# A change to a kernel

A Trainium2 kernel in Tile. Each change is traced through the code before it is run; then its result is given, and at the end why.

## The reference

~~~python
import math
import jax, jax.numpy as jnp
from jax import lax
import numpy as np
D_MODEL = 1024
BATCH = 1
SEQ = 1024
DEPTH = 2
CHUNK = 64
MEM_LEN = 256
N_MIXERS = 2
N_A = (DEPTH + 1) // 2
N_B = DEPTH // 2
D_LRU = D_MODEL // 2
LRU_BLOCKS = 8
LRU_BLK = D_LRU // LRU_BLOCKS
CONV_WIDTH = 4
LRU_C = 8.0
FOX_HEADS = 8
FOX_HD = 64
FOX_WIDTH = FOX_HEADS * FOX_HD
Q_BLOCK = 128
XA_HEADS = 4
XA_HD = 128
XA_WIDTH = XA_HEADS * XA_HD
D_FF = 4 * D_MODEL
EPS = 1e-6
NEG_INF = -1e30
kernel_name = "hybrid_rglru_fox_memxattn_trunk"
def rms_norm(x, g):
    xf = x.astype(jnp.float32)
    y = xf * lax.rsqrt(jnp.mean(xf * xf, axis=-1, keepdims=True) + EPS)
    return (y * g.astype(jnp.float32)).astype(x.dtype)
def _lin_combine(left, right):
    a1, b1 = left
    a2, b2 = right
    return a1 * a2, a2 * b1 + b2
def rglru_group(h, w_in, conv_w, conv_b, w_r, b_r, w_i, b_i, lam):
    B, S, _ = h.shape
    proj = h @ w_in
    u, gate, xq = jnp.split(proj, [D_LRU, 2 * D_LRU], axis=-1)
    u = lax.conv_general_dilated(
        u, conv_w[:, None, :].astype(u.dtype), window_strides=(1,),
        padding=[(CONV_WIDTH - 1, 0)], dimension_numbers=("NWC", "WIO", "NWC"),
        feature_group_count=D_LRU) + conv_b
    ub = u.reshape(B, S, LRU_BLOCKS, LRU_BLK)
    r = jax.nn.sigmoid(jnp.einsum("bsnc,ncd->bsnd", ub, w_r).reshape(B, S, D_LRU) + b_r)
    i = jax.nn.sigmoid(jnp.einsum("bsnc,ncd->bsnd", ub, w_i).reshape(B, S, D_LRU) + b_i)
    log_a = -LRU_C * r.astype(jnp.float32) * jax.nn.softplus(-lam.astype(jnp.float32))
    a = jnp.exp(log_a)
    b = jnp.sqrt(-jnp.expm1(2.0 * log_a)) * (i.astype(jnp.float32) * u.astype(jnp.float32))
    _, hs = lax.associative_scan(_lin_combine, (a, b), axis=1)
    y = hs.astype(h.dtype) * jax.nn.gelu(gate, approximate=True)
    return y, xq
def fox_group(h, w_in, b_f, q_gain, k_gain):
    B, S, _ = h.shape
    n_qb = S // Q_BLOCK
    proj = h @ w_in
    q, k, v, f_logit, xq = jnp.split(
        proj, [FOX_WIDTH, 2 * FOX_WIDTH, 3 * FOX_WIDTH, 3 * FOX_WIDTH + FOX_HEADS], axis=-1)
    q = rms_norm(q.reshape(B, S, FOX_HEADS, FOX_HD), q_gain)
    k = rms_norm(k.reshape(B, S, FOX_HEADS, FOX_HD), k_gain)
    v = v.reshape(B, S, FOX_HEADS, FOX_HD)
    log_f = jax.nn.log_sigmoid(f_logit.astype(jnp.float32) + b_f.astype(jnp.float32))
    c = jnp.cumsum(log_f, axis=1).transpose(0, 2, 1)
    kh = k.transpose(0, 2, 1, 3)
    vh = v.transpose(0, 2, 1, 3)
    q_blocks = q.reshape(B, n_qb, Q_BLOCK, FOX_HEADS, FOX_HD).transpose(1, 0, 3, 2, 4)
    c_blocks = c.reshape(B, FOX_HEADS, n_qb, Q_BLOCK).transpose(2, 0, 1, 3)
    q_pos = jnp.arange(S, dtype=jnp.int32).reshape(n_qb, Q_BLOCK)
    k_pos = jnp.arange(S, dtype=jnp.int32)
    scale = 1.0 / math.sqrt(FOX_HD)
    def one_block(args):
        qb, cb, pos = args
        s = jnp.einsum("bhqd,bhkd->bhqk", qb, kh).astype(jnp.float32) * scale
        s = s + cb[..., :, None] - c[:, :, None, :]
        s = jnp.where(pos[:, None] >= k_pos[None, :], s, NEG_INF)
        p = jax.nn.softmax(s, axis=-1)
        return jnp.einsum("bhqk,bhkd->bhqd", p.astype(vh.dtype), vh)
    o = lax.map(one_block, (q_blocks, c_blocks, q_pos))
    o = o.transpose(1, 0, 3, 2, 4).reshape(B, S, FOX_WIDTH)
    return o, xq
def memory_group(xq, mem, g_mem, w_kv, q_gain, k_gain):
    B, S, _ = xq.shape
    M = mem.shape[1]
    kv = rms_norm(mem, g_mem) @ w_kv
    k, v = jnp.split(kv, [XA_WIDTH], axis=-1)
    q = rms_norm(xq.reshape(B, S, XA_HEADS, XA_HD), q_gain)
    k = rms_norm(k.reshape(B, M, XA_HEADS, XA_HD), k_gain)
    v = v.reshape(B, M, XA_HEADS, XA_HD)
    s = jnp.einsum("bshd,bmhd->bhsm", q, k).astype(jnp.float32) * (1.0 / math.sqrt(XA_HD))
    p = jax.nn.softmax(s, axis=-1)
    o = jnp.einsum("bhsm,bmhd->bshd", p.astype(v.dtype), v)
    return o.reshape(B, S, XA_WIDTH)
def sqrelu_mlp(h, w1, w2):
    return jnp.square(jax.nn.relu(h @ w1)) @ w2
def setup_inputs(seed: int = 0) -> dict:
    key = jax.random.key(seed)
    ks = jax.random.split(key, 32)
    f32 = jnp.float32
    def nrm(k, shape, fan_in):
        return jax.random.normal(k, shape, f32) * (fan_in ** -0.5)
    def gain(k, shape):
        return 1.0 + 0.05 * jax.random.normal(k, shape, f32)
    def small(k, shape):
        return 0.02 * jax.random.normal(k, shape, f32)
    x = jax.random.normal(ks[0], (BATCH, SEQ, D_MODEL), f32)
    mem = jax.random.normal(ks[1], (BATCH, MEM_LEN, D_MODEL), f32)
    a_c = jax.random.uniform(ks[2], (N_A, D_LRU), f32, 0.9, 0.999)
    s_lam = a_c ** (1.0 / LRU_C)
    lru_lambda = jnp.log(s_lam) - jnp.log1p(-s_lam)
    return {
        "x": x,
        "mem": mem,
        "norm_mix": gain(ks[3], (DEPTH, D_MODEL)),
        "norm_mem": gain(ks[4], (DEPTH, D_MODEL)),
        "w_mem_kv": nrm(ks[5], (DEPTH, D_MODEL, 2 * XA_WIDTH), D_MODEL),
        "xa_q_gain": gain(ks[6], (DEPTH, XA_HD)),
        "xa_k_gain": gain(ks[7], (DEPTH, XA_HD)),
        "w_out": nrm(ks[8], (DEPTH, D_LRU + XA_WIDTH, D_MODEL), D_LRU + XA_WIDTH),
        "norm_mlp": gain(ks[9], (DEPTH, D_MODEL)),
        "w_mlp_in": nrm(ks[10], (DEPTH, D_MODEL, D_FF), D_MODEL),
        "w_mlp_out": nrm(ks[11], (DEPTH, D_FF, D_MODEL), D_FF),
        "w_in_a": nrm(ks[12], (N_A, D_MODEL, 2 * D_LRU + XA_WIDTH), D_MODEL),
        "conv_w": nrm(ks[13], (N_A, CONV_WIDTH, D_LRU), CONV_WIDTH),
        "conv_b": small(ks[14], (N_A, D_LRU)),
        "w_rgate": nrm(ks[15], (N_A, LRU_BLOCKS, LRU_BLK, LRU_BLK), LRU_BLK),
        "b_rgate": small(ks[16], (N_A, D_LRU)),
        "w_igate": nrm(ks[17], (N_A, LRU_BLOCKS, LRU_BLK, LRU_BLK), LRU_BLK),
        "b_igate": small(ks[18], (N_A, D_LRU)),
        "lru_lambda": lru_lambda,
        "w_in_b": nrm(ks[19], (N_B, D_MODEL, 3 * FOX_WIDTH + FOX_HEADS + XA_WIDTH), D_MODEL),
        "b_forget": jax.random.uniform(ks[20], (N_B, FOX_HEADS), f32, 1.0, 6.0),
        "fox_q_gain": gain(ks[21], (N_B, FOX_HD)),
        "fox_k_gain": gain(ks[22], (N_B, FOX_HD)),
    }
def reference(x, mem, norm_mix, norm_mem, w_mem_kv, xa_q_gain, xa_k_gain, w_out,
              norm_mlp, w_mlp_in, w_mlp_out, w_in_a, conv_w, conv_b, w_rgate, b_rgate,
              w_igate, b_igate, lru_lambda, w_in_b, b_forget, fox_q_gain, fox_k_gain):
    for layer in range(DEPTH):
        h = rms_norm(x, norm_mix[layer])
        j = layer // N_MIXERS
        if layer % N_MIXERS == 0:
            y_mix, xq = rglru_group(h, w_in_a[j], conv_w[j], conv_b[j], w_rgate[j], b_rgate[j],
                                    w_igate[j], b_igate[j], lru_lambda[j])
        else:
            y_mix, xq = fox_group(h, w_in_b[j], b_forget[j], fox_q_gain[j], fox_k_gain[j])
        y_mem = memory_group(xq, mem, norm_mem[layer], w_mem_kv[layer],
                             xa_q_gain[layer], xa_k_gain[layer])
        x = x + jnp.concatenate([y_mix, y_mem], axis=-1) @ w_out[layer]
        x = x + sqrelu_mlp(rms_norm(x, norm_mlp[layer]), w_mlp_in[layer], w_mlp_out[layer])
    return x
_drawn_inputs = setup_inputs
def setup_inputs(seed=0):
    import zlib
    import numpy as np
    out = dict(_drawn_inputs(seed))
    spreads = {}
    factors = {'norm_mem': 8.0,
     'xa_q_gain': 8.0,
     'xa_k_gain': 8.0,
     'b_rgate': 34.062,
     'b_igate': 29.835,
     'fox_q_gain': 22.446,
     'fox_k_gain': 22.699}
    for name, (base, spread) in spreads.items():
        noise = np.random.default_rng([zlib.crc32(name.encode()), seed]).standard_normal(out[name].shape)
        drawn = base * np.exp(spread * noise) if base else spread * noise
        out[name] = __import__('jax').numpy.asarray(drawn.astype(out[name].dtype))
    for name, factor in factors.items():
        out[name] = (out[name] * factor).astype(out[name].dtype)
    return out
~~~

## The kernel

This version passes the check below. Parts that the changes do not touch are left out, as marked.

~~~python
import math
from collections import deque
from contextlib import ExitStack
import concourse.bass as bass
import concourse.tile as tile
from concourse import mybir
from concourse.masks import make_identity
from concourse._compat import with_exitstack
F32 = mybir.dt.float32
F32R = mybir.dt.float32r
I32 = mybir.dt.int32
AF = mybir.ActivationFunctionType
ALU = mybir.AluOpType
AX = mybir.AxisListType
PSUM = bass.MemoryType.PSUM
DRAM = bass.MemoryType.DRAM
P = 128
S = 1024
D = 1024
H = 512
KD = 8
M = 256
DFF = 4096
EPS = 1e-6
# ... lines 25 to 27 left out
MAGIC = 12582912.0
BIG = 3.0e38
GELU_C = math.sqrt(2.0 / math.pi)
PCOLS = {}
def _layout():
    n = 0
    for name, w in (
        ("gmix0", 8), ("gmix1", 8), ("gmem0", 8), ("gmem1", 8), ("gmlp0", 8), ("gmlp1", 8),
        ("xq0", 1), ("xq1", 1), ("xk0", 1), ("xk1", 1), ("conv", 16), ("convb", 4),
        ("br", 4), ("bi", 4), ("lam", 4), ("fq", 1), ("fk", 1), ("bf", 8),
    ):
        PCOLS[name] = (n, w)
        n += w
    return n
NPAR = _layout()
class Slots:
    def __init__(self, tiles):
        self.free_ = deque(tiles)
        self.low = len(tiles)
    def get(self):
        t = self.free_.popleft()
        self.low = min(self.low, len(self.free_))
        return t
    def put(self, *ts):
        for t in ts:
            self.free_.append(t)
def drain(g):
    for _ in g:
        pass
def advance(g, n=1):
    live = True
    for _ in range(n):
        if next(g, StopIteration) is StopIteration:
            live = False
            break
    return live
def weave(main, side, rate):
    acc = 0.0
    for _ in main:
        acc += rate
        k = int(acc)
        acc -= k
        advance(side, k)
def chain(*gs):
    for g in gs:
        yield from g
PRM = {
    "nz": 4,
    "xorder": 0,
    "in_a0": 0.3, "xq0": 0.7, "in_u1": 1.0,
    "in_g1": 1.0, "xq1": 1.0, "op0": 1.0, "op1": 0.3,
    "fp00": 1.0, "mid": 1.2, "fp10": 0.8, "fp11": 1.0, "opx": 0.8, "opl": 0.5,
    "cp_xa0": 0, "cp_xa1": 0, "cp_xb0": 0, "cp_xb1": 0, "cp_f00": 0, "cp_f01": 0, "cp_f10": 0, "cp_f11": 0,
    "cp_kv0": 0, "cp_kv1": 0,
    "pa": (1, 3), "pb0": (), "pb1": (), "pb2": (), "pm0": (), "pm1": (),
}
class Builder:
    NR = 58
    NF = 25
    FW = 515
    PB = {"pj": 2, "s": 2, "pt": 3, "o": 1}
    def __init__(self, ctx, tc, ins, out):
        self.tc, self.nc, self.ins, self.out = tc, tc.nc, ins, out
        nc = self.nc
        cst = ctx.enter_context(tc.tile_pool(name="cst", bufs=1))
        self.sm = ctx.enter_context(tc.tile_pool(name="sm", bufs=2))
        self.ps = ctx.enter_context(tc.tile_pool(name="ps", bufs=1, space=PSUM))
        self.dr = ctx.enter_context(tc.tile_pool(name="dr", bufs=1, space=DRAM))
        self.cst = cst
        self.R = Slots([cst.tile([P, 512], F32R, name=f"r{i}") for i in range(self.NR)])
        self.F = Slots([cst.tile([P, self.FW], F32, name=f"f{i}") for i in range(self.NF)])
        self.wraw = [cst.tile([P, 1056], F32, name=f"wr{i}") for i in range(2)]
        self.whi = [cst.tile([P, 1056], F32R, name=f"wh{i}") for i in range(3)]
        self.wlo = [cst.tile([P, 1056], F32R, name=f"wl{i}") for i in range(3)]
        self.par = cst.tile([P, NPAR], F32, name="par")
        nc.sync.dma_start(self.par, ins["par"])
        self.ident = cst.tile([P, P], F32, name="ident")
        make_identity(nc, self.ident)
        self.ones = cst.tile([P, P], F32, name="ones")
        nc.vector.memset(self.ones, 1.0)
        self.cD = cst.tile([P, 1], F32, name="cD")
        nc.vector.memset(self.cD, 1.0 / D)
        self.grp = None
        self.grp_prev, self.grp_cur = [], []
        self.plan = []
        self.wpos = self.wload = self.wrawn = 0
        self.rs_tok = [None, None]
# ... lines 115 to 117 left out
        self.uid = 0
        self.pool_parts = PRM["pa"]
        self.done = set()
        self.hid = {}
# ... lines 122 to 127 left out
    def nm(self, s):
        self.uid += 1
        return f"{s}_{self.uid}"
    def pc(self, name, i=0, n=1):
        a = PCOLS[name][0] + i
        return self.par[:, a:a + n]
    def psum(self, tag):
        return self.ps.tile([P, 512], F32, tag=tag, bufs=self.PB[tag], name=self.nm("ps" + tag))
    def small(self, n, tag, bufs=2):
        return self.sm.tile([P, n], F32, tag=tag, bufs=bufs, name=self.nm(tag))
    def after(self, later, earlier):
        self.tc.add_manual_dep(
            later.ins, earlier.ins.name,
            mybir.DependencyInfo(mybir.DependencyClass.NoSync, mybir.DependencyReason.DATA),
            reason="order")
    def tab(self, grp, *a, **k):
        i = self.nc.scalar.activation(*a, **k)
        if grp != self.grp:
            self.grp = grp
            self.grp_prev, self.grp_cur = self.grp_cur, []
            for p in self.grp_prev:
                self.after(i, p)
        else:
            self.after(i, self.grp_cur[0])
        self.grp_cur.append(i)
        return i
    def _wbuf(self, i, bufs):
        return bufs[i % len(bufs)][:, :self.plan[i][1]]
    def _wraw(self, upto):
        while self.wrawn < min(len(self.plan), upto):
            i = self.wrawn
            self.nc.sync.dma_start(self._wbuf(i, self.wraw), self.plan[i][0])
            self.wrawn += 1
    def _wsplit(self, upto):
        nc = self.nc
        while self.wload < min(len(self.plan), upto):
            i = self.wload
            self._wraw(i + 1)
            n = self.plan[i][1]
            parts = self.plan[i][2]
            raw, hi, lo = (self._wbuf(i, b) for b in (self.wraw, self.whi, self.wlo))
            for q in range(parts):
                s = slice(q * n // parts, (q + 1) * n // parts)
                nc.scalar.activation(hi[:, s], raw[:, s], AF.Copy)
                eng = nc.gpsimd if q in self.pool_parts else nc.vector
                eng.tensor_tensor(lo[:, s], raw[:, s], hi[:, s].bitcast(F32), ALU.subtract)
            self.wload += 1
            self._wraw(self.wload + 2)
    def wnext(self):
        i = self.wpos
        self.wpos += 1
        self._wsplit(i + 3)
        return self._wbuf(i, self.whi), self._wbuf(i, self.wlo)
    def wpair(self):
        i = self.wpos
        self.wpos += 2
        self._wsplit(i + 3)
        return [(self._wbuf(j, self.whi), self._wbuf(j, self.wlo)) for j in (i, i + 1)]
    def mm(self, out, terms):
        n = len(terms)
        for j, (a, b) in enumerate(terms):
            self.nc.tensor.matmul(out, lhsT=a, rhs=b, start=(j == 0), stop=(j == n - 1))
    def mmq(self, out, terms, q):
        n = len(terms)
        for j, (a, b) in enumerate(terms):
            self.nc.tensor.matmul(out, lhsT=a, rhs=b, start=(j == 0), stop=(j == n - 1))
            if (j + 1) % q == 0 and j + 1 < n:
                yield
    @staticmethod
    def t3(ah, al, bh, bl):
        return [(ah, bh), (ah, bl), (al, bh)]
    def rsqrt(self, v, n, tag):
        nc = self.nc
        y = self.small(n, tag)
        t = self.small(n, tag + "t")
        nc.vector.tensor_scalar(y.bitcast(I32), v.bitcast(I32), -0.5, float(0x5F3759DF), ALU.mult, ALU.add)
        for _ in range(3):
            nc.vector.tensor_tensor(t, y, y, ALU.mult)
            nc.vector.scalar_tensor_tensor(t, t, -0.5, v, ALU.mult, ALU.mult)
            nc.vector.scalar_tensor_tensor(y, t, 1.5, y, ALU.add, ALU.mult)
        return y
    def log1p_exp_negabs(self, z, n, tag):
        nc = self.nc
        V = nc.vector
# ... lines 212 to 237 left out
    def sqacc(self, k, h, xt, eng=None):
        nc = self.nc
        sq = self.F.get()
        nc.scalar.activation(sq[:, :H], xt, AF.Square)
        if k == 0:
            self.ss[h] = sq
        else:
            (eng or nc.gpsimd).tensor_tensor(self.ss[h][:, :H], self.ss[h][:, :H], sq[:, :H], ALU.add)
            self.F.put(sq)
    def split(self, xt, g, n=H):
        hi, lo = self.R.get(), self.R.get()
        self.nc.scalar.activation(hi[:, :n], xt, AF.Copy, scale=g)
        self.nc.vector.scalar_tensor_tensor(lo[:, :n], xt, g, hi[:, :n].bitcast(F32), ALU.mult, ALU.subtract)
        return hi, lo
    def split_sb(self, src, n=H):
        hi, lo = self.R.get(), self.R.get()
        self.nc.scalar.activation(hi[:, :n], src, AF.Copy)
        self.nc.vector.tensor_tensor(lo[:, :n], src, hi[:, :n].bitcast(F32), ALU.subtract)
        return hi, lo
    def norm_fin(self, h, bcast):
        drain(self.norm_fin_g(h, bcast))
    def norm_fin_g(self, h, bcast):
        nc = self.nc
        ss = self.ss[h]
        st = self.psum("o")
        for t in range(4):
            self.mm(st[:, t:t + 1], [(ss[:, t * P:(t + 1) * P], self.cD)])
        self.vx[h] = self.small(4, f"vx{h}")
        nc.vector.tensor_scalar(self.vx[h], st[:, :4], EPS, None, ALU.add)
        self.rs_tok[h] = self.rsqrt(self.vx[h], 4, f"rst{h}")
        self.F.put(ss)
        if bcast:
            yield
            dg = self.F.get()
            for t in range(4):
                nc.vector.tensor_scalar(dg[:, t * P:(t + 1) * P], self.ident, self.rs_tok[h][:, t:t + 1], None, ALU.mult)
            pb = self.psum("o")
            self.mm(pb, [(self.ones, dg[:, :H])])
            self.rsb[h] = dg
            nc.scalar.activation(dg[:, :H], pb, AF.Copy)
    def load_x(self, k, h, src):
        x = self.F.get()
        self.nc.sync.dma_start(x[:, :H], src[k, :, h * H:(h + 1) * H])
        return x
    def norm_split(self, h, g, src, stats):
        xs = self.xg[h] = []
        for k in range(8):
            x = self.load_x(k, h, src)
            if stats:
                self.sqacc(k, h, x[:, :H])
            xs.append(self.split(x[:, :H], self.pc(g, k)))
            self.F.put(x)
            yield
    def xg_free(self, h):
        for hi, lo in self.xg[h]:
            self.R.put(hi, lo)
    def tok_proj(self, xs, t, ws, n):
        ps = self.psum("pj")
        c = slice(t * P, (t + 1) * P)
        terms = []
        for k in range(8):
            wh, wl = ws[k // 4]
            s = slice((k % 4) * n, (k % 4 + 1) * n)
            terms += self.t3(xs[k][0][:, c], xs[k][1][:, c], wh[:, s], wl[:, s])
        yield from self.mmq(ps[:, :n], terms, 12)
        return ps
    def raw_stats(self, ps, raw, st, hd, dve):
        nc = self.nc
        if dve:
            nc.vector.tensor_copy(raw, ps[:, :M])
        else:
            nc.scalar.activation(raw, ps[:, :M], AF.Copy)
        sq = self.F.get()
        nc.scalar.activation(sq[:, :M], raw, AF.Square)
        nc.vector.reduce_sum(st, sq[:, :M].rearrange("p (a b) -> p a b", b=hd), AX.X)
        self.F.put(sq)
    def plan_kv(self, l, idx=range(8)):
        for c in idx:
            self.plan.append((self.ins["wkv"][l * 8 + c], 1024, 4))
    def kv(self, l):
        nc = self.nc
# ... lines 319 to 324 left out
        for i in range(4):
            a, b = self.R.get(), self.R.get()
            rel += [a, b]
            for j in range(2):
# ... lines 329 to 332 left out
                xs.append((a[:, s], b[:, s]))
            sq = ss if i == 0 else self.F.get()
            nc.scalar.activation(sq[:, :H], raw[i][:, :H], AF.Square)
            if i:
                nc.gpsimd.tensor_tensor(ss[:, :H], ss[:, :H], sq[:, :H], ALU.add)
                self.F.put(sq)
        self.F.put(*raw)
# ... lines 340 to 345 left out
        for c in range(2):
            ws = self.wpair()
            for t in range(2):
                ps = yield from self.tok_proj(xs, t, ws, M)
                self.raw_stats(ps, kn[t][:, c * M:(c + 1) * M], kst[:, t * 4 + c * 2:t * 4 + c * 2 + 2], P, PRM[f"cp_kv{l}"])
                yield
        st = self.psum("o")
# ... lines 353 to 364 left out
        for t in range(2):
            v3 = kn[t][:, :H].rearrange("p (a b) -> p a b", b=P)
            nc.vector.tensor_tensor(v3, v3, rk[:, t * 4:(t + 1) * 4].unsqueeze(2).broadcast_to([P, 4, P]), ALU.mult)
        self.vM = [(self.R.get(), self.R.get()) for _ in range(2)]
        for c in range(2):
# ... lines 370 to 383 left out
            kt = self.R.get()
            nc.scalar.activation(kt[:, :M], pt[:, :M], AF.Copy, scale=gkq)
            nc.vector.scalar_tensor_tensor(kt[:, M:], pt[:, :M], gkq, kt[:, :M].bitcast(F32), ALU.mult, ALU.subtract)
            self.kT.append(kt)
        self.F.put(*kn)
    def kv_free(self):
        self.R.put(*self.kT)
        for a, b in self.vM:
            self.R.put(a, b)
    def xq_proj(self, h, l=0):
        nc = self.nc
        raw = [self.F.get() for _ in range(4)]
        st = self.small(16, "xst", 1)
        for c in range(2):
            ws = self.wpair()
            for t in range(4):
                ps = yield from self.tok_proj(self.xg[h], t, ws, M)
                self.raw_stats(ps, raw[t][:, c * M:(c + 1) * M], st[:, t * 4 + c * 2:t * 4 + c * 2 + 2], P, PRM[f"cp_x{'ab'[l]}{h}"])
                yield
        ve = self.small(4, "fve", 1)
        nc.vector.tensor_scalar(ve, self.vx[h], EPS, None, ALU.mult)
        for t in range(4):
            s4 = st[:, t * 4:(t + 1) * 4]
            nc.vector.tensor_scalar(s4, s4, 1.0 / 128, ve[:, t:t + 1], ALU.mult, ALU.add)
        r = self.rsqrt(st, 16, "xr")
        for t in range(4):
            v3 = raw[t][:, :H].rearrange("p (a b) -> p a b", b=P)
            nc.gpsimd.tensor_tensor(v3, v3, r[:, t * 4:(t + 1) * 4].unsqueeze(2).broadcast_to([P, 4, P]), ALU.mult)
        self.xraw = raw
    def xattn(self, h):
        nc = self.nc
        raw = self.xraw
        xqs = []
        for hd in range(4):
            pt = self.psum("pt")
            for t in range(4):
                nc.tensor.transpose(pt[:, t * P:(t + 1) * P], raw[t][:, hd * P:(hd + 1) * P], self.ident)
            xqs.append(self.split_sb(pt))
            yield
        self.F.put(*raw)
        pts = [[], []]
        def scores(pr):
            for t in range(4):
                sp = self.psum("s")
                for j in range(2):
                    qh, ql = xqs[2 * pr + j]
                    kt = self.kT[2 * pr + j]
                    c = slice(t * P, (t + 1) * P)
                    self.mm(sp[:, j * M:(j + 1) * M], self.t3(qh[:, c], ql[:, c], kt[:, :M], kt[:, M:]))
                nb = self.small(2, "xnb")
                nc.vector.reduce_max(nb, sp.rearrange("p (a b) -> p a b", b=M), AX.X)
                nc.vector.tensor_scalar(nb, nb, -1.0, None, ALU.mult)
                p = self.F.get()
                sm = self.small(2, "xsm")
                for j in range(2):
# ... lines 439 to 442 left out
                for j in range(2):
                    nc.gpsimd.tensor_scalar(p[:, j * M:(j + 1) * M], p[:, j * M:(j + 1) * M], rc[:, j:j + 1], 0.0, ALU.mult, ALU.add)
                pts[pr].append(p)
                yield
# ... lines 447 to 449 left out
        def values(pr):
            pend = None
            o = None
            def pv(hd, mt, ph, pl, o):
                vh, vl = self.vM[mt]
                c = slice(hd * P, (hd + 1) * P)
                for q, (a, b) in enumerate(self.t3(vh[:, c], vl[:, c], ph, pl)):
                    nc.tensor.matmul(o, lhsT=a, rhs=b, start=(mt == 0 and q == 0), stop=(mt == 1 and q == 2))
                self.R.put(ph, pl)
                if mt == 1:
                    ys.append(self.split_sb(o))
            for j in range(2):
                hd = 2 * pr + j
                for mt in range(2):
# ... lines 464 to 466 left out
                    ph, pl = self.split_sb(pt)
                    if pend is not None:
                        pv(*pend)
                    if mt == 0:
# ... lines 471 to 477 left out
        a, b = scores(1), values(0)
        live = True
        while live:
            x1, x2 = advance(a), advance(b)
            live = x1 or x2
            yield
        yield from values(1)
    def plan_st(self, name, idx):
        for i in idx:
            self.plan.append((self.ins[name][i], 1024, 1))
    def plan_mv(self, name, idx=range(4)):
        for i in idx:
            self.plan.append((self.ins[name][i], 1024, 4))
    def proj_T(self, xs, tag="pj"):
        wh, wl = self.wnext()
        ps = self.psum(tag)
        terms = []
        for k in range(8):
            c = slice(k * P, (k + 1) * P)
            terms += self.t3(wh[:, c], wl[:, c], xs[k][0], xs[k][1])
        yield from self.mmq(ps, terms, 6)
        return ps
    def lru_init(self):
        nc = self.nc
        self.halo = [self.cst.tile([P, 3], F32, name=f"halo{m}") for m in range(4)]
        self.hsl = [self.cst.tile([P, 1], F32, name=f"hsl{m}") for m in range(4)]
        for m in range(4):
            nc.vector.memset(self.halo[m], 0.0)
    def lru_setup(self):
        nc = self.nc
        lam = self.pc("lam", 0, 4)
        L = self.log1p_exp_negabs(lam, 4, "spl")
# ... lines 510 to 512 left out
        self.sp4 = self.cst.tile([P, 4], F32, name="sp4")
        self.sp8 = self.cst.tile([P, 4], F32, name="sp8")
# ... lines 515 to 549 left out
    def lru_gate(self, h, m, ps):
        nc = self.nc
        g, t = self.F.get(), self.F.get()
        G, T = g[:, :H], t[:, :H]
        nc.vector.tensor_tensor(G, ps, self.rsb[h][:, :H], ALU.mult)
        nc.scalar.activation(T, G, AF.Square)
        nc.gpsimd.tensor_scalar(T, T, 0.044715, 1.0, ALU.mult, ALU.add)
        nc.gpsimd.tensor_tensor(T, T, G, ALU.mult)
        self.tab("e", T, T, AF.Tanh, scale=GELU_C)
        nc.vector.scalar_tensor_tensor(G, T, 1.0, G, ALU.add, ALU.mult)
        self.F.put(t)
        return g
    def lru_scan(self, h, ri):
        nc = self.nc
        V = nc.vector
# ... lines 565 to 574 left out
        for m in range(4):
# ... lines 576 to 580 left out
            V.tensor_scalar(t[:, n], t[:, n], -1.0, 2.0, ALU.mult, ALU.add)
            nc.gpsimd.tensor_tensor(r0[:, n], r0[:, n], t[:, n], ALU.mult)
            self.F.put(t)
            self.tab("q", r[:, n], r[:, n], AF.Sqrt, scale=4.0)
            yield
        ys = []
        for m in range(4):
            r, i = ri[m]
            inv = r0s[m]
            nc.gpsimd.tensor_tensor(r[:, n], r[:, n], inv[:, n], ALU.mult)
            V.tensor_tensor(i[:, n], i[:, n], r[:, n], ALU.mult)
            V.tensor_scalar(inv[:, n], inv[:, n], 2.0, -1.0, ALU.mult, ALU.add)
            V.tensor_tensor_scan(r[:, n], inv[:, n], i[:, n], 0.0 if h == 0 else self.hsl[m], ALU.mult, ALU.add)
            if h == 0:
                V.tensor_copy(self.hsl[m], r[:, 511:512])
# ... lines 596 to 599 left out
    def lru_out(self, h, gts):
        self.ymix[h] = []
        n = slice(0, H)
        for g, r in zip(gts, self.hs[h]):
            self.nc.vector.scalar_tensor_tensor(g[:, n], g[:, n], 0.5, r[:, n], ALU.mult, ALU.mult)
            self.ymix[h].append(self.split_sb(g[:, n]))
            self.F.put(g, r)
            yield
    def outproj(self, h, ks, src, dst, gain, last):
        nc = self.nc
        if last and gain is not None:
            self.xg[h] = []
            self.x[h] = []
        for m in range(8):
# ... lines 614 to 617 left out
            for i, k in enumerate(ks):
                c = slice(i * P, (i + 1) * P)
                terms += self.t3(wh[:, c], wl[:, c], *(self.ymix[h][k] if k < 4 else self.ymem[h][k - 4]))
            yield from self.mmq(ps, terms, 6)
            xv = x[:, :H]
            nc.vector.tensor_tensor(xv, xv, ps, ALU.add)
            if last:
                self.sqacc(m, h, xv, None if gain is None else nc.vector)
            if dst is not None:
                nc.sync.dma_start(dst[m, :, h * H:(h + 1) * H], xv)
            if last and gain is not None:
                self.xg[h].append(self.split(xv, self.pc(gain, m)))
                self.x[h].append(x)
            else:
                self.F.put(x)
            yield
        for k in ks:
            self.R.put(*(self.ymix[h][k] if k < 4 else self.ymem[h][k - 4]))
    def outproj2(self, h, k0, k1, src, gain, side):
        nc = self.nc
# ... lines 638 to 640 left out
        def terms(ks, ws):
            t = []
            for i, k in enumerate(ks):
                c = slice(i * P, (i + 1) * P)
                t += self.t3(ws[0][:, c], ws[1][:, c], *(self.ymix[h][k] if k < 4 else self.ymem[h][k - 4]))
            return t
        def part(ps, ks, first, last):
            ts = terms(ks, self.wnext())
            for j, (a, b) in enumerate(ts):
                nc.tensor.matmul(ps, lhsT=a, rhs=b, start=(first and j == 0), stop=(last and j == len(ts) - 1))
                if j == 5:
                    yield
        for m in range(n):
            pss.append(self.psum(tags[m]))
            yield from part(pss[m], k0, True, False)
            advance(side, 2)
            yield
        drain(side)
        self.xg[h] = []
        self.x[h] = []
        for m in range(8):
            x = self.load_x(m, h, src)
            if m == n:
                pss.append(self.psum("pj"))
                yield from part(pss[m], k0, True, False)
            yield from part(pss[m], k1, False, True)
            xv = x[:, :H]
            nc.vector.tensor_tensor(xv, xv, pss[m], ALU.add)
            self.sqacc(m, h, xv, nc.vector)
            self.xg[h].append(self.split(xv, self.pc(gain, m)))
            self.x[h].append(x)
            yield
        for k in k0 + k1:
            self.R.put(*(self.ymix[h][k] if k < 4 else self.ymem[h][k - 4]))
    def kv_gw_free(self):
        self.kv_free()
        for a, b in self.gw:
            self.R.put(a, b)
        yield
    def plan_mlp(self, l):
        w1 = [(self.ins["w1"][l * 32 + m], 1024, 1) for m in range(32)]
        w2 = [(self.ins["w2"][l * 32 + i], 1024, 1) for i in range(32)]
        self.plan += w1[0:4]
        for g in range(8):
            self.plan += w1[4 * (g + 1):4 * (g + 1) + 2]
            self.plan += w2[4 * g:4 * g + 4]
            self.plan += w1[4 * (g + 1) + 2:4 * (g + 2)]
    def mlp_z(self, m, hs, hook=None):
        nc = self.nc
        wh, wl = self.wnext()
        for h in hs:
            xs = self.xg[h]
            ps = self.psum("pj")
            terms = []
            for k in range(8):
                c = slice(k * P, (k + 1) * P)
                terms += self.t3(wh[:, c], wl[:, c], xs[k][0], xs[k][1])
            yield from self.mmq(ps, terms, 6)
            if hook is not None and h == 1:
                hook()
            r = self.F.get()
            n = slice(0, H)
            nc.vector.scalar_tensor_tensor(r[:, n], ps, 0.0, self.rsb[h][:, n], ALU.max, ALU.mult)
            hi, lo = self.R.get(), self.R.get()
            nc.scalar.activation(hi, r[:, n], AF.Square)
            nc.gpsimd.tensor_tensor(r[:, n], r[:, n], r[:, n], ALU.mult)
            nc.vector.tensor_tensor(lo, r[:, n], hi.bitcast(F32), ALU.subtract)
            self.F.put(r)
            self.hid[(m, h)] = (hi, lo)
            yield
    def mlp_early(self, nz):
        for m in range(nz):
            yield from self.mlp_z(m, (0,))
    def mlp(self, l, src, nz, nxt=None):
        nc = self.nc
        hid = self.hid
        for m in range(4):
            drain(self.mlp_z(m, (1,) if m < nz else (0, 1), (lambda: self.norm_fin(1, True)) if m == 0 else None))
        self.x[0] = [self.load_x(k, 0, src) for k in range(8)]
        for g in range(8):
            if g < 7:
                for m in range(4 * g + 4, 4 * g + 6):
                    drain(self.mlp_z(m, (0, 1)))
            else:
                for h in range(2):
                    self.xg_free(h)
                    self.F.put(self.rsb[h])
                if l == 0:
                    advance(nxt)
                    self.xg[0] = []
            for c in range(4):
                wh, wl = self.wnext()
                for d in range(2):
                    dm = 2 * c + d
                    for h in range(2):
                        ps = self.psum("pj")
                        terms = []
                        for kk in range(4):
                            s = slice(kk * M + d * P, kk * M + (d + 1) * P)
                            terms += self.t3(wh[:, s], wl[:, s], *hid[(4 * g + kk, h)])
                        self.mm(ps, terms)
                        x = self.x[h][dm][:, :H]
                        nc.vector.tensor_tensor(x, x, ps, ALU.add)
                        if g == 7:
                            if l == 0:
                                nc.sync.dma_start(self.xs[dm, :, h * H:(h + 1) * H], x)
                                self.sqacc(dm, h, x, nc.vector if h == 0 else None)
                                if h == 0:
                                    self.xg[0].append(self.split(x, self.pc("gmix1", dm)))
                            else:
                                nc.sync.dma_start(self.out[dm, :, h * H:(h + 1) * H], x)
                            self.F.put(self.x[h][dm])
            for m in range(4 * g, 4 * g + 4):
                for h in range(2):
                    self.R.put(*hid[(m, h)])
            if g < 7:
                for m in range(4 * g + 6, 4 * g + 8):
                    drain(self.mlp_z(m, (0, 1)))
    def fox_setup(self):
        nc = self.nc
        self.tri = self.cst.tile([P, P], F32, name="tri")
        nc.gpsimd.memset(self.tri, 1.0)
        nc.gpsimd.affine_select(out=self.tri, in_=self.tri, pattern=[[1, P]], base=0,
                                channel_multiplier=-1, compare_op=ALU.is_ge, fill=0.0)
        self.idr = self.cst.tile([P, P], F32R, name="idr")
        nc.scalar.activation(self.idr, self.ident, AF.Copy)
        self.msk = self.cst.tile([P, P], F32R, name="msk")
        t = self.F.get()
        nc.gpsimd.memset(t[:, :P], 0.0)
        nc.gpsimd.affine_select(out=t[:, :P], in_=t[:, :P], pattern=[[-1, P]], base=0,
                                channel_multiplier=1, compare_op=ALU.is_ge, fill=1.0e30)
        nc.scalar.activation(self.msk, t[:, :P], AF.Copy)
        self.F.put(t)
        self.gk8 = self.cst.tile([P, 1], F32, name="gk8")
        nc.vector.tensor_scalar(self.gk8, self.pc("fk"), -0.125, None, ALU.mult)
        self.cs = self.dr.tile([2, 32, P], F32, name="cscr")
        self.kscr = self.dr.tile([2, 8, 2, 64, H], F32, name="kscr")
        self.qscr = self.dr.tile([2, 8, 2, 64, H], F32, name="qscr")
        self.yscr = self.dr.tile([4, P, H], F32, name="yscr")
        self.carry = None
    def plan_fox(self, c):
        for w in ("wkb", "wqb"):
            self.plan_mv(w, (2 * c, 2 * c + 1))
        for kk in range(2):
            self.plan.append((self.ins[f"wvb{c}"][kk], 1024 if c else 1056, 4))
    def fox_proj(self, h, c):
        nc = self.nc
        xs = self.xg[h]
        rs = self.rs_tok[h]
        raw = [self.F.get() for _ in range(4)]
        st = self.small(32, "fst", 1)
        for w in range(2):
            ws = self.wpair()
            for t in range(4):
                ps = yield from self.tok_proj(xs, t, ws, M)
                self.raw_stats(ps, raw[t][:, w * M:(w + 1) * M], st[:, t * 8 + w * 4:t * 8 + w * 4 + 4], 64, PRM[f"cp_f{h}{c}"])
                yield
        ve = self.small(4, "fve", 1)
        nc.vector.tensor_scalar(ve, self.vx[h], EPS, None, ALU.mult)
        for t in range(4):
            s8 = st[:, t * 8:(t + 1) * 8]
            nc.vector.tensor_scalar(s8, s8, 1.0 / 64, ve[:, t:t + 1], ALU.mult, ALU.add)
        r = self.rsqrt(st, 32, "fr")
        for t in range(4):
            v3 = raw[t][:, :H].rearrange("p (a b) -> p a b", b=64)
            nc.vector.tensor_tensor(v3, v3, r[:, t * 8:(t + 1) * 8].unsqueeze(2).broadcast_to([P, 8, 64]), ALU.mult)
        def trans(i):
            pt = self.psum("pt")
            for t in range(4):
                nc.tensor.transpose(pt[:, t * P:(t + 1) * P], raw[t][:, i * P:(i + 1) * P], self.ident)
            hi, lo = self.split(pt, self.gk8 if i < 2 else self.pc("fq"))
            scr = self.kscr if i < 2 else self.qscr
            hd = 4 * c + 2 * (i % 2)
            for j, x in enumerate((hi, lo)):
                nc.sync.dma_start(scr[h, hd:hd + 2, j], x.bitcast(F32))
            self.R.put(hi, lo)
        if c == 0:
            fl = self.small(32, "fl", 1)
            fl3 = fl.rearrange("p (a t) -> p a t", t=4)
        ws = self.wpair()
        n = 256 if c else 264
        for t in range(4):
            ps = yield from self.tok_proj(xs, t, ws, n)
            v = self.R.get()
            v4 = v.rearrange("p (a b) -> p a b", b=P)
            src = ps[:, :M].rearrange("p (a b) -> p a b", b=64)
            nc.scalar.activation(v4[:, :, 0:64], src, AF.Copy, scale=rs[:, t:t + 1])
            nc.vector.scalar_tensor_tensor(v4[:, :, 64:128], src, rs[:, t:t + 1],
                                           v4[:, :, 0:64].bitcast(F32), ALU.mult, ALU.subtract)
            self.vst[(4 * h + t, c)] = v
            if c == 0:
                nc.vector.scalar_tensor_tensor(fl3[:, :, t], ps[:, 256:264], rs[:, t:t + 1],
                                               self.pc("bf", 0, 8), ALU.mult, ALU.add)
# ... lines 834 to 839 left out
    def fox_decay(self, h, fl):
        nc = self.nc
        L = self.log1p_exp_negabs(fl, 32, "lf")
# ... lines 843 to 852 left out
        if h == 0:
            nc.vector.memset(pre3[:, :, 0], 0.0)
        else:
            nc.vector.tensor_copy(pre3[:, :, 0], self.carry)
        for t in range(4):
# ... lines 858 to 865 left out
        ct = self.sm.tile([32, P], F32, tag="ct", bufs=1, name=self.nm("ct"))
# ... lines 867 to 869 left out
    def fox_load(self, h, hd):
        nc = self.nc
        qs = []
        for j in range(2):
            q = self.R.get()
            nc.gpsimd.dma_start(q, self.qscr[h, hd, j:j + 1].broadcast_to([2, 64, H]))
            qs.append(q)
        ks = []
        for b in range(h + 1):
            k = self.R.get()
            nc.gpsimd.dma_start(k, self.kscr[b, hd].rearrange("a p t -> (a p) t"))
            ks.append(k)
        return qs, ks
    def fox_ck(self, h, hd):
        ck = []
        for b in range(h + 1):
            c = self.F.get()
            self.nc.sync.dma_start(c[:, :H], self.cs[b, hd * 4:(hd + 1) * 4].rearrange("a b -> (a b)").unsqueeze(0).broadcast_to([P, H]))
            ck.append(c)
        return ck
    def fox_scores(self, h, hd, qk, ps):
# ... lines 891 to 893 left out
        for i in range(4):
            row, mn = [], None
            for b in range(h + 1):
                n = H if b < h else (i + 1) * P
                sp = self.psum("s")
                c = slice(i * P, (i + 1) * P)
                for a, q in enumerate(qs):
                    nc.tensor.matmul(sp[:, :n], lhsT=q[:, c], rhs=ks[b][:, :n], start=(a == 0), stop=(a == 1 and b < h))
                if b == h:
                    nc.tensor.matmul(sp[:, i * P:n], lhsT=self.idr, rhs=self.msk, start=False, stop=True)
                s = self.F.get()
                m2 = self.small(1, f"mn{b}", 3)
                nc.vector.tensor_tensor_reduce(s[:, :n], sp[:, :n], ck[b][:, :n], 1.0,
                                               BIG if mn is None else mn, ALU.add, ALU.min, accum_out=m2)
                mn = m2
                row.append((s, n))
# ... lines 910 to 916 left out
            for s, n in row:
                nc.gpsimd.tensor_scalar(s[:, :n], s[:, :n], rc, 0.0, ALU.mult, ALU.add)
            ps.append([s for s, _ in row])
            yield
        self.R.put(*qs, *ks)
        self.F.put(*ck)
    def fox_pv(self, h, hd, ps):
# ... lines 924 to 926 left out
        def pv(j, c, ph, pl):
            v = self.vst[(j, hd // 4)][:, (hd % 4) * P:(hd % 4 + 1) * P]
            nc.tensor.matmul(o[:, c], lhsT=v, rhs=ph[:, c], start=(j == 0), stop=False)
            nc.tensor.matmul(o[:, c], lhsT=v, rhs=pl[:, c], start=False, stop=(j == nj - 1))
            self.R.put(ph, pl)
        pend = None
        for j in range(nj):
            b, jj = j // 4, j % 4
            lo_i = jj if b == h else 0
            pt = self.psum("pt")
            for i in range(lo_i, 4):
# ... lines 938 to 942 left out
            if jj == 3:
                self.F.put(*[row[b] for row in ps])
            if pend is not None:
                pv(*pend)
            pend = (j, c, ph, pl)
# ... lines 948 to 951 left out
        n = slice(0, H)
        a, b = (slice(0, 64), slice(64, 128)) if hd % 2 == 0 else (slice(64, 128), slice(0, 64))
        nc.scalar.activation(self.osum[a, n], o[b, :], AF.Copy)
        nc.vector.tensor_tensor(self.osum[a, n], self.osum[a, n], o[a, :], ALU.add)
        if hd % 2:
            if h == 0:
                nc.sync.dma_start(self.yscr[hd // 2], self.osum[:, n])
            else:
                self.ymix[h].append(self.split_sb(self.osum[:, n]))
            self.F.put(self.osum)
        yield
    def fox(self, h):
# ... lines 964 to 966 left out
        for hd in range(9):
            while hd < 8 and (h, hd // 4) not in self.done:
                yield
            if hd < 8:
                ps = []
                if qk is None:
                    qk = self.fox_load(h, hd)
                sc = self.fox_scores(h, hd, qk, ps)
                qk = None
            else:
                sc = iter(())
            pv = self.fox_pv(h, hd - 1, pend) if hd else iter(())
            live = True
            rows = 0
            while live:
                live = advance(sc)
                rows += 1
                for _ in range(1 + h):
                    live = advance(pv) or live
                yield
            pend = ps
    def run(self):
        self.xs = self.dr.tile([8, P, S], F32, name="xspill")
        nc = self.nc
        xT = self.ins["xT"]
        K_M, K_X, K_0, K_1 = [4, 5, 6, 7], [0, 1, 2, 3], [0, 1], [2, 3]
        self.plan_st("wina", range(4))
        for m in range(4):
            self.plan_kv(0, (2 * m, 2 * m + 1))
            self.plan_st("wina", (4 + m,))
        self.plan_mv("wxqa")
        self.plan_mv("wxqa")
        self.plan_st("wina", range(8))
        self.plan_st("wout0", range(8))
        w0 = self.ins["wout0"]
        self.plan += [(w0[m, :, 0:512], 512, 1) for m in range(7)]
        self.plan += [(w0[m, :, 512:1024], 512, 1) for m in range(7)]
        self.plan += [(w0[7, :, 0:512], 512, 1), (w0[7, :, 512:1024], 512, 1)]
        self.plan_mlp(0)
        self.plan_kv(1)
        self.plan_mv("wxqb")
        self.plan_fox(0)
        self.plan_fox(1)
        self.plan += [(self.ins["wout1m"][m], 512, 1) for m in range(8)]
        self.plan_mv("wxqb")
        self.plan_fox(0)
        self.plan_fox(1)
        self.plan += [(self.ins["wout1x"][m], 512, 1) for m in range(8)]
        self.plan += [(self.ins["wout1m"][m], 512, 1) for m in range(8)]
        self.plan += [(self.ins["w1"][32 + m], 1024, 1) for m in range(PRM["nz"])]
        self.plan += [(self.ins["wout1x"][m], 512, 1) for m in range(8)]
        self.plan_mlp(1)
        self._wraw(1)
        nrm = [self.norm_split(h, "gmix0", xT, True) for h in range(2)]
        advance(nrm[0], 4)
        self._wraw(2)
        drain(nrm[0])
        kv = self.kv(0)
        gts = [[], []]
        ris = [{}, {}]
        def in_a0():
            ucs = {}
            h = 0
            nf = self.norm_fin_g(h, True)
            ps = []
            self.lru_init()
            for m in range(4):
                ps.append((yield from self.proj_T(self.xg[h], "pj" if m < 2 else "s")))
                if m < 2:
                    advance(nf)
                    yield
                if m == 1:
                    for j in range(2):
                        ucs[j] = self.lru_u(h, j, ps[j])
                    self.lru_setup()
                    advance(kv)
                elif m > 1:
                    ucs[m] = self.lru_u(h, m, ps[m])
                    yield
            for m in range(3):
                ris[h][m] = self.lru_gates(h, m, ucs[m])
            for m in range(4):
                for _ in range(4):
                    advance(kv)
                    yield
                ps = yield from self.proj_T(self.xg[h])
# ... lines 1053 to 1056 left out
            self.F.put(self.rsb[h])
            drain(kv)
        ucs1 = {}
        def in_u1():
            for m in range(4):
                ps = yield from self.proj_T(self.xg[1])
                ucs1[m] = self.lru_u(1, m, ps)
                yield
        def in_g1():
            for m in range(4):
                ps = yield from self.proj_T(self.xg[1])
                gts[1].append(self.lru_gate(1, m, ps))
                yield
            self.F.put(self.rsb[1])
        side = nrm[1]
        weave(in_a0(), side, PRM["in_a0"])
        drain(side)
        lru0 = chain(self.lru_scan(0, ris[0]), self.lru_out(0, gts[0]))
        weave(self.xq_proj(0), lru0, PRM["xq0"])
        drain(lru0)
        self.xg_free(0)
        self.norm_fin(1, True)
        xa0 = self.xattn(0)
        weave(self.xq_proj(1), xa0, PRM["xq1"])
        weave(in_u1(), xa0, PRM["in_u1"])
        drain(xa0)
        for m in range(4):
            ris[1][m] = self.lru_gates(1, m, ucs1[m])
        side = [self.xattn(1), self.lru_scan(1, ris[1])]
        side = chain(*side[::-1 if PRM["xorder"] else 1])
        weave(in_g1(), side, PRM["in_g1"])
        self.xg_free(1)
        side = chain(side, self.lru_out(1, gts[1]))
        weave(self.outproj(0, K_M + K_X, xT, self.xs, None, True), side, PRM["op0"])
        side = chain(side, self.kv_gw_free())
        ns = self.norm_split(0, "gmlp0", self.xs, False)
        self.norm_fin(0, True)
        weave(self.outproj2(1, K_M, K_X, xT, "gmlp0", side), ns, PRM["op1"])
        drain(ns)
        kv = self.kv(1)
        self.pool_parts = PRM["pm0"]
        self.mlp(0, self.xs, 0, kv)
        self.fox_setup()
        self.norm_fin(0, False)
        drain(kv)
        self.vst = {}
        drain(self.xq_proj(0, 1))
        self.norm_fin(1, False)
        xa = self.xattn(0)
        self.pool_parts = PRM["pb0"]
        weave(self.fox_proj(0, 0), xa, PRM["fp00"])
        drain(xa)
        fx = self.fox(0)
        opm = self.outproj(0, K_M, self.xs, self.xs, None, False)
        drain(self.fox_proj(0, 1))
        self.xg_free(0)
        weave(chain(opm, self.norm_split(1, "gmix1", self.xs, False), self.xq_proj(1, 1)), fx, PRM["mid"])
        drain(fx)
        xa = self.xattn(1)
        self.pool_parts = PRM["pb1"]
# ... lines 1117 to 1128 left out
        def early():
            yield from self.outproj(0, K_X, self.xs, self.xs, None, True)
            self.norm_fin(0, True)
            ns = self.norm_split(0, "gmlp1", self.xs, False)
            op = self.outproj(1, K_M, self.xs, self.xs, None, False)
            for k, _ in enumerate(op):
                if k % 4 == 3:
                    advance(ns)
                yield
            drain(ns)
            yield from self.mlp_early(NZ)
        NZ = PRM["nz"]
# ... lines 1141 to 1148 left out
def kernel_body(ctx: ExitStack, tc: tile.TileContext, ins, out):
    Builder(ctx, tc, ins, out).run()
def _pack(inp):
    import numpy as np
    f = {k: np.ascontiguousarray(np.asarray(v)) for k, v in inp.items()}
    C = np.ascontiguousarray
    def st(w):
        k, n = w.shape
        return C(w.reshape(k // P, P, n // P, P).transpose(2, 1, 0, 3).reshape(n // P, P, k))
    def mv(w, width=256, kc=4):
        k, n = w.shape
        return C(w.reshape(k // (P * kc), kc, P, n // width, width).transpose(3, 0, 2, 1, 4)
                 .reshape(-1, P, kc * width))
# ... lines 1162 to 1173 left out
    w0, w1 = (f["w_out"][l].reshape(8, P, D) for l in range(2))
# ... lines 1175 to 1191 left out
    def put(name, a):
        s, w = PCOLS[name]
        par[:, s:s + w] = a
    def cols(v):
        return v.reshape(-1, P).T
# ... lines 1197 to 1207 left out
    put("fq", np.tile(f["fox_q_gain"][0], 2)[:, None])
    put("fk", np.tile(f["fox_k_gain"][0], 2)[:, None])
# ... lines 1210 to 1212 left out
def kernel(**inputs):
# ... lines 1214 to 1219 left out
    for name, a in arrays.items():
        feed[f"in_{name}_dram"] = a
        args[name] = nc.dram_tensor(f"in_{name}_dram", a.shape, mybir.dt.from_np(a.dtype), kind="ExternalInput").ap()
    out = nc.dram_tensor("out_0_dram", (8, P, S), F32, kind="ExternalOutput").ap()
# ... lines 1224 to 1229 left out
~~~

## The check

Each version is built for the chip and then run in the instruction-level simulator with its race detector on. The run must end, and the outputs must be finite and agree with the reference within bounds. A version can fail by a data race, a semaphore race, a deadlock, NaN or inf, wrong values, a read of memory that it has not written, or a refusal by the build. The simulator fills memory that was never written with NaN and refuses most reads of bytes that still belong to an earlier tile. Tile gives a tile its slot at its first write; tiles of one tag take their slots in the order in which the code first writes them, while other ready work may be reordered; a deadlock over slots is found when the kernel is built.

## Change 1, to the kernel above

~~~diff
--- before.py
+++ after.py
@@ -71,7 +71,12 @@
 def chain(*gs):
     for g in gs:
         yield from g
+CHOICE = {f"v3_{a}{b}": range(5) for a in range(2) for b in range(2)}
+CHOICE.update({f"x3_{a}{b}": range(5) for a in "ab" for b in range(2)})
+CHOICE["nz"] = range(5)
 PRM = {
+    "v3_00": 0, "v3_01": 0, "v3_10": 0, "v3_11": 0,
+    "x3_a0": 4, "x3_a1": 4, "x3_b0": 4, "x3_b1": 4,
     "nz": 4,
     "xorder": 0,
     "in_a0": 0.3, "xq0": 0.7, "in_u1": 1.0,
@@ -408,7 +413,7 @@
         r = self.rsqrt(st, 16, "xr")
         for t in range(4):
             v3 = raw[t][:, :H].rearrange("p (a b) -> p a b", b=P)
-            nc.gpsimd.tensor_tensor(v3, v3, r[:, t * 4:(t + 1) * 4].unsqueeze(2).broadcast_to([P, 4, P]), ALU.mult)
+            (nc.gpsimd if t < PRM[f"x3_{'ab'[l]}{h}"] else nc.vector).tensor_tensor(v3, v3, r[:, t * 4:(t + 1) * 4].unsqueeze(2).broadcast_to([P, 4, P]), ALU.mult)
         self.xraw = raw
     def xattn(self, h):
         nc = self.nc
@@ -677,10 +682,10 @@
         for a, b in self.gw:
             self.R.put(a, b)
         yield
-    def plan_mlp(self, l):
+    def plan_mlp(self, l, nz):
         w1 = [(self.ins["w1"][l * 32 + m], 1024, 1) for m in range(32)]
         w2 = [(self.ins["w2"][l * 32 + i], 1024, 1) for i in range(32)]
-        self.plan += w1[0:4]
+        self.plan += w1[nz:4] + (w1[0:4] if nz else [])
         for g in range(8):
             self.plan += w1[4 * (g + 1):4 * (g + 1) + 2]
             self.plan += w2[4 * g:4 * g + 4]
@@ -696,7 +701,7 @@
                 c = slice(k * P, (k + 1) * P)
                 terms += self.t3(wh[:, c], wl[:, c], xs[k][0], xs[k][1])
             yield from self.mmq(ps, terms, 6)
-            if hook is not None and h == 1:
+            if hook is not None:
                 hook()
             r = self.F.get()
             n = slice(0, H)
@@ -714,8 +719,16 @@
     def mlp(self, l, src, nz, nxt=None):
         nc = self.nc
         hid = self.hid
-        for m in range(4):
-            drain(self.mlp_z(m, (1,) if m < nz else (0, 1), (lambda: self.norm_fin(1, True)) if m == 0 else None))
+        nf = self.norm_fin_g(1, True)
+        step = lambda: advance(nf)
+        if nz:
+            for m in range(nz, 4):
+                drain(self.mlp_z(m, (0,), step))
+            for m in range(4):
+                drain(self.mlp_z(m, (1,), step))
+        else:
+            for m in range(4):
+                drain(self.mlp_z(m, (0, 1), step))
         self.x[0] = [self.load_x(k, 0, src) for k in range(8)]
         for g in range(8):
             if g < 7:
@@ -803,7 +816,7 @@
         r = self.rsqrt(st, 32, "fr")
         for t in range(4):
             v3 = raw[t][:, :H].rearrange("p (a b) -> p a b", b=64)
-            nc.vector.tensor_tensor(v3, v3, r[:, t * 8:(t + 1) * 8].unsqueeze(2).broadcast_to([P, 8, 64]), ALU.mult)
+            (nc.gpsimd if t < PRM[f"v3_{h}{c}"] else nc.vector).tensor_tensor(v3, v3, r[:, t * 8:(t + 1) * 8].unsqueeze(2).broadcast_to([P, 8, 64]), ALU.mult)
         def trans(i):
             pt = self.psum("pt")
             for t in range(4):
@@ -1002,7 +1015,7 @@
         self.plan += [(w0[m, :, 0:512], 512, 1) for m in range(7)]
         self.plan += [(w0[m, :, 512:1024], 512, 1) for m in range(7)]
         self.plan += [(w0[7, :, 0:512], 512, 1), (w0[7, :, 512:1024], 512, 1)]
-        self.plan_mlp(0)
+        self.plan_mlp(0, 0)
         self.plan_kv(1)
         self.plan_mv("wxqb")
         self.plan_fox(0)
@@ -1015,7 +1028,7 @@
         self.plan += [(self.ins["wout1m"][m], 512, 1) for m in range(8)]
         self.plan += [(self.ins["w1"][32 + m], 1024, 1) for m in range(PRM["nz"])]
         self.plan += [(self.ins["wout1x"][m], 512, 1) for m in range(8)]
-        self.plan_mlp(1)
+        self.plan_mlp(1, PRM["nz"])
         self._wraw(1)
         nrm = [self.norm_split(h, "gmix0", xT, True) for h in range(2)]
         advance(nrm[0], 4)
~~~

### Trace

1. Hunks in diff order.
 - `CHOICE` and new `PRM` keys: `v3_00..v3_11` = 0, `x3_a0..x3_b1` = 4. Python data only.
 - `xq_proj`: the engine of the normalising multiply on `raw[t]` is chosen by `t < PRM[f"x3_{'ab'[l]}{h}"]`. It touches F slots and the `xr` small tile.
 - `plan_mlp(l, nz)`: the order and number of weight entries at the head of the MLP plan.
 - `mlp_z`: the hook now runs for every `h`, not only `h == 1`.
 - `mlp`: the hook changes from the whole `self.norm_fin(1, True)` to one `advance` of a shared generator `nf`. The head loop splits on `nz`. It touches `ss[1]`, PSUM tag "o", `rs_tok[1]`, `rsb[1]`.
 - `fox_proj`: the engine of the `v3` multiply is chosen by `t < PRM[f"v3_{h}{c}"]`.
 - `run`: `plan_mlp(0, 0)` and `plan_mlp(1, PRM["nz"])`.

2. Engine choice in `xq_proj`. Do the keys exist, and does the engine change? `'ab'[l]` with l in {0,1} and h in {0,1} gives `x3_a0`, `x3_a1`, `x3_b0`, `x3_b1`, all present with value 4. For t = 0, 1, 2, 3 the test `t < 4` is true, so GpSimd is used every time, as before the change. Both operands are SBUF tiles, which GpSimd can reach. Nothing changes.

3. Engine choice in `fox_proj`. h and c in {0,1} give `v3_00` to `v3_11`, all 0; `t < 0` is never true, so `nc.vector` is used for all four t. Identical instructions result.

4. Weight plan against consumption. Does the plan still feed the right stationary tiles?
 Layer 0: `plan_mlp(0, 0)` gives `w1[0:4] + []`, 4 entries. `mlp(0, self.xs, 0, kv)` takes the `else` branch: `mlp_z(m, (0, 1), step)` for m = 0..3, one `wnext()` each, 4 entries. Matched.
 Layer 1: `PRM["nz"]` = 4, so `w1[4:4] + w1[0:4]` = 4 entries, the same list as before. With nz = 4 in `mlp`, `range(4, 4)` is empty, then `mlp_z(m, (1,), step)` for m = 0..3 takes 4 entries. The early part takes its own `w1[32 + m]` entries, unchanged. The remaining group order is not touched. The plan holds.

5. How the generator steps. `norm_fin_g(1, True)` has one `yield`, under `if bcast:`. The first `next` runs the statistics matmuls, sets `self.vx[h]` and `self.rs_tok[h]`, executes `self.F.put(ss)`, and stops at the `yield`. Only the second `next` executes `dg = self.F.get()`, the diagonal products, the ones matmul, `self.rsb[h] = dg` and the copy from PSUM. `advance(nf)` has n = 1, so each hook call makes exactly one `next`. The old hook called `norm_fin`, which is `drain(self.norm_fin_g(h, bcast))`, so both halves ran in one hook. The question is whether two hook calls happen before the first read of `rsb[1]`.

6. Layer 0, nz = 0. `mlp_z(0, (0, 1), step)`:
 - h = 0: hook call 1 does the first half for half 1; then `self.rsb[0]` is read. It was set by `self.norm_fin(0, True)` in `run` before `outproj2`.
 - h = 1: hook call 2 runs the second half and sets `self.rsb[1]`; then `nc.vector.scalar_tensor_tensor(r[:, n], ps, 0.0, self.rsb[h][:, n], ALU.max, ALU.mult)` reads the new tile.
 - m = 1, h = 0: hook call 3 gets StopIteration and does nothing harmful. m = 3 likewise.
 Tag "o" has one buffer; `st` is last read by the `vx` instruction before `pb` is first written, and no other "o" tile sits between them. F slots: `ss` goes back before `dg` is taken, as before. Layer 0 closes as right.

7. Layer 1, nz = 4. The call of `mlp` for layer 1 lies in the left-out lines after `NZ = PRM["nz"]`. The printed lines show `mlp_early(NZ)` and a layer-1 plan built with the same number; the `nz` parameter of `mlp` has no other use, since layer 0 passes 0. With nz = 4:
 - `mlp_z(0, (1,), step)`: after the matmuls, hook call 1 runs only the first half. `self.rsb[1]` is not assigned. The very next vector instruction reads `self.rsb[1][:, n]`.
 - `mlp_z(1, (1,), step)`: hook call 2 assigns `self.rsb[1] = dg`, and the read is right.
 - m = 2, 3: right, the generator is finished.
 So the m = 0 trip reads whatever object `self.rsb[1]` still names.

8. What does `self.rsb[1]` name at that time? It was set by layer 0's `mlp`, and at g == 7 of that layer `self.F.put(self.rsb[h])` returned the tile to the F deque. Between the two MLPs the printed calls are `norm_fin(0, False)`, `norm_fin(1, False)` and, in `early`, `norm_fin(0, True)`; none sets `rsb[1]`. The attribute still exists, so no Python error arises. A left-out line could in principle set it for layer 1, but the passing version computed it in the hook, and `norm_fin_g` consumes and frees `ss[1]`, so a second run would return the same slot twice.

9. What bytes are in that tile? The F tiles are 25 permanent `cst` tiles passed around by a Python deque; `put` does not release them to Tile, so the read is not of a released tile. The deque is first in, first out, and the fox phase takes hundreds of F slots (`raw`, `s`, `ck`, `x`, `osum`, and so on), so the slot holds later fox, projection or residual data. The bytes were written, at least by the layer-0 broadcast over columns 0 to 511. So no NaN from unwritten memory follows, and the accesses to the tile are ordered as ordinary accesses of one tile; no race follows either. Could it be huge? `fox_setup` writes 1.0e30 into the first 128 columns of one F slot, but that slot cycles and is reused afterwards; the values left there are finite activations.

10. Effect. `hid[(0, 1)]` becomes the square of relu(ps) times foreign values instead of 1/rms per token. It is consumed at g = 0 by all eight `dm` outputs of half h = 1, so all D rows for tokens 512 to 1023 of the final output take an error from one of 32 hidden blocks. The scale is not a per-token reciprocal norm and is unlike it across partitions, so the error is not a rounding matter.

11. Weighing. The engine choices, the plan and layer 0 close. The layer-1 m = 0 read happens in program order on every schedule, before the broadcast scale is assigned. The reading is ordered and of written memory, so neither a race nor a refusal is expected; the forecast is finite, wrong values in the second half of the tokens. The main uncertainty is the left-out call of `mlp` for layer 1.

Verdict before the run: it gives wrong values (chance of passing: 5 in 100).

### Result

The version gave wrong values.

~~~text
output 0 (1, 1024, 1024): relative error 5.242e+04 (under 2e-2 is asked for); farthest at (0, 786, 684): -11911451.0 for 5.478987693786621
~~~

## Trying a fix

Step 7 found this fault. The farthest element, (0, 786, 684), is -11911451.0 for 5.478987693786621 at relative error 5.242e+04; token 786 lies in the half that step 10 names. The repair must finish `nf` before the first read of `self.rsb[1]` when `nz` is 4.

~~~diff
--- before.py
+++ after.py
@@ -726,5 +726,5 @@
                 drain(self.mlp_z(m, (0,), step))
             for m in range(4):
-                drain(self.mlp_z(m, (1,), step))
+                drain(self.mlp_z(m, (1,), lambda: drain(nf)))
         else:
             for m in range(4):
~~~

The first half-1 trip now runs whatever is left of `nf` before reading `self.rsb[1]`, for every nonzero `nz`; later trips drain a finished generator. With `nz` at 4 this is the order of the passing kernel, so F slots and the PSUM tag "o" meet no new demand. The stepping in half-0 trips and in layer 0 stays. The remaining risk is a fault in layer 0's split steps or in left-out lines, hidden by the large error, which looks small. Chance of passing: 95 in 100.

The patched version passed the check.

The pass confirms that finishing `nf` before the first read of `self.rsb[1]` removes the wrong values; the patched version was not run on a chip. It cures the fault. At `nz` = 4 it gives up the one-step pace in layer 1, while layer 0 keeps `step`, as do the half-0 trips that `nz` from 1 to 3 would add to layer 1. The other values that `CHOICE["nz"]` allows, and the GpSimd choices for `v3`, were not run.

## Why change 1 failed

The rule comes from the code: the tile a generator assigns after its `yield` is new only after the second `next`, so the read must follow two hook calls or one `drain`. Before the change the hook was the whole `self.norm_fin(1, True)`, which drains the generator, so one call was enough on either branch. The program itself reads the wrong tile in order, so a chip would be harmed too; not run.

The trace in hindsight. The forecast was right, and for the right cause. Step 7 decided it by counting hook calls against the single `yield`; step 8 identified the stale tile, and step 9 showed why the read is ordered and of written memory. The call of `mlp` for layer 1 is left out, so `nz` = 4 there was inferred from the plan and `mlp_early(NZ)`. The pass of the patched version, which differs only in the `nz` branch, places the fault in that branch and bears the inference out. The slot's contents in step 9 remain unprinted; the result shows only that they gave finite, wrong output.

To carry over. When a whole call in a hook becomes one step of a generator, count the hook calls on each branch against the generator's yields, and check that the step which assigns the result runs before the first read.
